# A change to a kernel

A Trainium2 kernel in Tile. Each change is traced through the code before it is run; then its result is given, and at the end why.

## The inputs

From the reference program:

~~~python
D_MODEL = 1024
BATCH = 1
SEQ = 2048
DEPTH = 2
DEC_BATCH = 8
DEC_SEQ = 1
PAST_LEN = 16384
PAGE_SIZE = 128
D_MIX = D_MODEL
BRANCH_W = D_MIX // 4
RET_HEADS = 4
RET_HEAD_DIM = BRANCH_W // RET_HEADS
HGRN_HEADS = 4
HGRN_HEAD_DIM = BRANCH_W // HGRN_HEADS
S5_CH_PER_GROUP = 16
S5_GROUPS = BRANCH_W // S5_CH_PER_GROUP
S5_STATE = 64
M2_HEAD_DIM = 64
M2_HEADS = BRANCH_W // M2_HEAD_DIM
M2_GROUPS = 2
M2_STATE = 64
M2_CONV = 4
M2_CONV_CH = BRANCH_W + 2 * M2_GROUPS * M2_STATE
CHUNK = 64
ROPE_BASE = 10000.0
EPS = 1e-6
EXP_CLIP = 60.0
PROJ_SIZES = (BRANCH_W, BRANCH_W, BRANCH_W, BRANCH_W,
              BRANCH_W, BRANCH_W, BRANCH_W, BRANCH_W,
              BRANCH_W, BRANCH_W,
              BRANCH_W, M2_CONV_CH, M2_HEADS)
PROJ_TOTAL = sum(PROJ_SIZES)
kernel_name = "hybrid_ret_hgrn2_s5_ssd_step"
_first_inputs = setup_inputs
_narrow_inputs = setup_inputs
~~~

The reference program's inputs, by name, type and shape:

~~~text
x_prompt: float32 [1, 2048, 1024]
x_sample: float32 [8, 1, 1024]
state_ret: float32 [2, 8, 4, 64, 64]
state_hgrn: float32 [2, 8, 4, 64, 64]
state_s5_re: float32 [2, 8, 16, 64]
state_s5_im: float32 [2, 8, 16, 64]
state_m2_ssm: float32 [2, 8, 4, 64, 64]
state_m2_conv: float32 [2, 8, 3, 512]
norm_w: float32 [2, 1024]
w_in: float32 [2, 1024, 3332]
ret_norm_w: float32 [2, 256]
hgrn_lb_logits: float32 [2, 256]
hgrn_norm_w: float32 [2, 256]
s5_A_re: float32 [2, 16, 64]
s5_A_im: float32 [2, 16, 64]
s5_log_dt: float32 [2, 16]
s5_B_re: float32 [2, 16, 64, 16]
s5_B_im: float32 [2, 16, 64, 16]
s5_C_re: float32 [2, 16, 16, 64]
s5_C_im: float32 [2, 16, 16, 64]
s5_D: float32 [2, 256]
s5_glu_w: float32 [2, 256, 256]
s5_glu_b: float32 [2, 256]
m2_conv_w: float32 [2, 4, 512]
m2_conv_b: float32 [2, 512]
m2_dt_bias: float32 [2, 4]
m2_A_log: float32 [2, 4]
m2_D: float32 [2, 4]
m2_norm_w: float32 [2, 256]
w_out: float32 [2, 1024, 1024]
final_norm_w: float32 [1024]
~~~

## The kernel

This version passes the check below. Parts that the changes do not touch are left out, as marked.

~~~python
import copy
import math
from contextlib import ExitStack
import numpy as np
import concourse.bass as bass
import concourse.tile as tile
from concourse import mybir
from concourse._compat import with_exitstack
F32 = mybir.dt.float32
F32R = mybir.dt.float32r
BF16 = mybir.dt.bfloat16
I32 = mybir.dt.int32
AF = mybir.ActivationFunctionType
ALU = mybir.AluOpType
AX = mybir.AxisListType
PSUM = bass.MemoryType.PSUM
DRAM = bass.MemoryType.DRAM
P = 128
D = 1024
KT = 8
TB = 512
WPRI = 100
SPRI = -100
DPRI = -50
MPRI = 0
NPRI = 50
SB = 1
SH = 0
DB = 0
DH = 0
GS = 'rpdmwf'
KS_LAST = (0, 2, 1, 3)
EPRI = 100
FPRI = 300
XPRI = 0
UV = ()
DW = 4
NWR = 6
NWH = 5
NXN = 2
NBIG = 10
NHALF = 10
NMIX = 8
NGP = 4
NMP = 4
NHN = 8
NACT = 2
EPS = 1e-6
E60 = math.exp(60.0)
PAST_LEN = 16384
ROPE_BASE = 10000.0
C_RQ, C_RV, C_GQ, C_GI, C_SU, C_SG, C_MZ, C_XBC, C_DT = 0, 512, 1024, 1536, 2048, 2304, 2560, 2816, 3328
PROJ = 3332
M_ID, M_TRI, M_STR, M_ONE, M_BLK, M_GS, M_S4, M_SB, M_GD, M_SEL, M_K8, M_R4, M_GM, M_D7, M_W = (
    0, 128, 256, 384, 512, 514, 516, 548, 580, 581, 709, 773, 901, 1413, 1429)
def rotary_tables(pos):
    half = 32
    inv = (1.0 / (np.float32(ROPE_BASE) ** (np.arange(half, dtype=np.float32) / np.float32(half)))).astype(np.float32)
    ang = (pos.astype(np.float32)[:, None] * inv[None, :]).astype(np.float32).astype(np.float64)
    return np.cos(ang), np.sin(ang)
def shape_constants(seq):
    h = np.arange(4, dtype=np.float64)
    log_gamma = np.log1p(-(2.0 ** (-5.0 - h)))
    t = np.arange(seq)
    cos, sin = rotary_tables(t)
    up = np.exp(log_gamma[None, :] * ((t % P) + 1)[:, None])
    dn = np.exp(log_gamma[None, :] * (P - 1 - t % P)[:, None]) * (64.0 ** -0.5)
    g = np.concatenate([up, dn], axis=1)
    rot = np.concatenate([g[:, :, None] * cos[:, None, :], g[:, :, None] * sin[:, None, :]], axis=1)
    rot = rot.reshape(seq, 512).astype(np.float32)
    cd, sd = rotary_tables(np.full((8,), PAST_LEN))
    gd = np.concatenate([np.ones(4), np.full(4, 64.0 ** -0.5)])
    rotd = np.concatenate([gd[None, :, None] * cd[:, None, :], gd[None, :, None] * sd[:, None, :]], axis=1)
    rotd = rotd.reshape(8, 512).astype(np.float32)
    m = np.zeros((P, M_W), np.float32)
    i = np.arange(P)
    m[:, M_ID : M_ID + P] = np.eye(P)
    m[:, M_TRI : M_TRI + P] = i[:, None] <= i[None, :]
    m[:, M_STR : M_STR + P] = i[:, None] > i[None, :]
    m[:, M_ONE : M_ONE + P] = 1.0
    m[:, M_BLK] = i < 64
    m[:, M_BLK + 1] = i >= 64
    for hd in range(4):
        m[:, M_GM + hd * P : M_GM + (hd + 1) * P] = np.exp(-log_gamma[hd] * P) * (i[:, None] <= i[None, :])
    for pr in range(2):
        m[:, M_GS + pr] = np.exp(log_gamma[2 * pr + i // 64] * P)
    m[:, M_D7 : M_D7 + 16] = (i[:, None] // 16 == 7) & (i[:, None] % 16 == np.arange(16)[None, :])
    m[:, M_S4 : M_S4 + 32] = (i // 4)[:, None] == np.arange(32)[None, :]
    m[:, M_SB : M_SB + 32] = (i // 4)[:, None] == (np.arange(32) // 4)[None, :]
    m[:, M_GD] = np.exp(log_gamma[(i // 4) % 4])
    m[:, M_K8 : M_K8 + 64] = 8.0 * (np.arange(64) + 1)[None, :]
# ... lines 92 to 101 stand in the diff
    nc = tc.nc
    V, G, S, T = nc.vector, nc.gpsimd, nc.scalar, nc.tensor
    E = lambda k: G if k in GS else V
    DEPTH = A["w_in"].shape[0]
    SEQ = A["x_prompt"].shape[1]
    NB = SEQ // TB
    x_in = A["x_prompt"][0]
    dbg = A.get("dbg")
    def pool(name, bufs, **kw):
        return ctx.enter_context(tc.tile_pool(name=name, bufs=bufs, **kw))
    cp = pool("const", 1)
    lp = pool("layer", 1)
    hnp = pool("hn", NHN)
    wrp = pool("wraw", NWR)
    whp = pool("whl", NWH)
    xnp = pool("xn", NXN)
    mxp = pool("mix", NMIX)
    bigp = pool("big", NBIG)
    halfp = pool("half", NHALF)
    u8p = pool("u8", 1)
    smp = pool("small", 2)
    gps = pool("gps", NGP, space=PSUM)
    mps = pool("mps", NMP, space=PSUM)
    drp = pool("dram", 1, space=DRAM)
    uid = [0]
    alt = [""]
    AB, AH = {"s": SB, "d": DB}, {"s": SH, "d": DH}
    def nm(s):
        uid[0] += 1
        return f"{s}_{uid[0]}"
    def big(shape=(P, 1024), dt=F32):
        if alt[0] and AB[alt[0]]:
            return smp.tile(list(shape), dt, name=nm("big"), tag="big" + alt[0], bufs=AB[alt[0]])
        return bigp.tile(list(shape), dt, name=nm("big"), tag="big")
    def half(shape=(P, 512), dt=F32):
        if alt[0] and AH[alt[0]]:
            return smp.tile(list(shape), dt, name=nm("half"), tag="half" + alt[0], bufs=AH[alt[0]])
        return halfp.tile(list(shape), dt, name=nm("half"), tag="half")
    def small(shape, tag, dt=F32, bufs=None):
        bufs = bufs or (1 if tag.startswith("d_") else 2)
        return smp.tile(list(shape), dt, name=nm(tag), tag=tag, bufs=bufs)
    class Scratch:
        def __init__(self, dt=F32):
            self.t, self.o = half(), 0
        def __call__(self, shape):
            n = int(np.prod(shape[1:]))
            v = self.t[: shape[0], self.o : self.o + n]
            self.o += n
            assert self.o <= 512
            if len(shape) > 2:
                names = " ".join(f"a{i}" for i in range(len(shape) - 1))
                v = v.rearrange(f"p ({names}) -> p {names}", **{f"a{i}": k for i, k in enumerate(shape[1:])})
            return v
    def junk():
        return smp.tile([P, 512], BF16, name=nm("junk"), tag="junk", bufs=1)
    def mbank():
        return mps.tile([P, 512], F32, name=nm("mb"), tag="mb")
    def ctile(shape, name, dt=F32):
        return cp.tile(list(shape), dt, name=name, tag=name)
    def ltile(shape, name, dt=F32, bufs=1):
        return lp.tile(list(shape), dt, name=nm(name), tag=name, bufs=bufs)
    mats = ctile([P, M_W], "mats")
    x_first = [big() for _ in range(4)]
    nw_rows = half([P, P])[0:8]
    with tc.high_priority(offset=2000):
        nc.sync.dma_start(x_first[0], x_in[0:P, :])
        nc.sync.dma_start(mats[:, 0:P], A["c_mats"][:, 0:P])
        nc.sync.dma_start(nw_rows, A["norm_w"][0].rearrange("(a p) -> a p", p=P))
        nc.sync.dma_start(x_first[1], x_in[P : 2 * P, :])
    with tc.high_priority(offset=XPRI):
# ... lines 172 to 178 stand in the diff
    strict = mats[:, M_STR : M_STR + P]
    ones = mats[:, M_ONE : M_ONE + P]
    blk2 = mats[:, M_BLK : M_BLK + 2]
    gM = mats[:, M_GM : M_GM + 512].rearrange("p (a r t) -> p a r t", a=2, r=2)
    hAs = [ctile([P, 2, P], f"hAb{i}") for i in range(2)]
    zbH, zbM = ctile([P, 2, TB], "zbH"), ctile([P, 2, TB], "zbM")
    hHs = [ctile([P, 2, P], f"hHb{i}") for i in range(2)]
    for z in [zbH, zbM] + hHs + hAs:
# ... lines 187 to 192 stand in the diff
            yield r, slice(64 * r, 64 * r + 64)
    def rsqrt(out, ss, n, inv):
        p = ss.shape[0]
        ms, xh, t = [small([P, 8], f"rs{i}")[:p, :n] for i in range(3)]
        V.tensor_scalar(ms, ss, inv, EPS, ALU.mult, ALU.add)
        V.tensor_scalar(xh, ss, -0.5 * inv, -0.5 * EPS, ALU.mult, ALU.add)
        V.tensor_scalar(out.bitcast(I32), ms.bitcast(I32), -0.5, 1597463007.0, ALU.mult, ALU.add)
        for _ in range(3):
            V.tensor_tensor(t, out, out, ALU.mult)
            V.tensor_tensor(t, t, xh, ALU.mult)
            V.scalar_tensor_tensor(out, t, 1.5, out, ALU.add, ALU.mult)
    x_mid = [drp.tile([SEQ, D], F32, name=f"xmid{i}", tag=f"xmid{i}") for i in range(DEPTH)]
    s5c = [[drp.tile([P, 1024], F32, name=f"s5c{i}_{j}", tag=f"s5c{i}_{j}") for j in range(7)] for i in range(DEPTH)]
    def s5_load(l, j):
        t = big()
        nc.sync.dma_start(t, s5c[l][j])
        return t
    hA = hH = hM = None
    carry = None
    convc = None
    class Layer:
        pass
    def load_layer(L):
        l = L.l
        rows = half([P, P])[0:56]
        A_ = A
        nc.sync.dma_start(rows[0:8], A_["norm_w"][l].rearrange("(a p) -> a p", p=P))
        nc.sync.dma_start(rows[8:10], A_["ret_norm_w"][l].rearrange("(a p) -> a p", p=P))
        nc.sync.dma_start(rows[10:12], A_["hgrn_norm_w"][l].rearrange("(a p) -> a p", p=P))
        nc.sync.dma_start(rows[12:14], A_["m2_norm_w"][l].rearrange("(a p) -> a p", p=P))
        nc.sync.dma_start(rows[14:18], A_["m2_conv_b"][l].rearrange("(a p) -> a p", p=P))
        nc.sync.dma_start(rows[18:34], A_["m2_conv_w"][l].rearrange("k (a p) -> (k a) p", p=P))
        nc.sync.dma_start(rows[34:36], A_["s5_glu_b"][l].rearrange("(a p) -> a p", p=P))
        nc.sync.dma_start(rows[36 : 36 + 2 * DEPTH], A_["hgrn_lb_logits"].rearrange("l (a p) -> (l a) p", p=P))
        nc.sync.dma_start(rows[40:48], A_["s5_A_re"][l].rearrange("(q r) p -> q (r p)", r=2))
        nc.sync.dma_start(rows[48:56], A_["s5_A_im"][l].rearrange("(q r) p -> q (r p)", r=2))
        if DEPTH == 1:
            nc.sync.dma_start(rows[38:40], A_["hgrn_lb_logits"].rearrange("l (a p) -> (l a) p", p=P))
        yield 4
        ps = mbank()
        T.transpose(ps[:, :56], rows, mats[:56, M_ID : M_ID + 56])
        vt = ltile([P, 56], "vt", bufs=2)
        V.tensor_copy(vt, ps[:, :56])
        L.vt = vt
        L.norm = vt[:, 0:8]
        L.ret_w, L.hgrn_w, L.m2_w = vt[:, 8:10], vt[:, 10:12], vt[:, 12:14]
        L.conv_b, L.conv_w, L.glu_b = vt[:, 14:18], vt[:, 18:34], vt[:, 34:36]
        L.are, L.aim = vt[:, 40:48], vt[:, 48:56]
        lbt = ltile([P, 4], "lbt", bufs=2)
        lb_calc(vt[:, 36 : 36 + 2 * DEPTH].rearrange("p (l a) -> p l a", a=2), l, lbt[:, 0:2], lbt[:, 2:4], P, 2)
        L.lb, L.olb = lbt[:, 0:2], lbt[:, 2:4]
        m2 = ltile([P, 12], "m2c", bufs=2)
        nc.sync.dma_start(m2[:, 0:4], A["m2_dt_bias"][l].partition_broadcast(P))
        nc.sync.dma_start(m2[:, 4:8], A["m2_A_log"][l].partition_broadcast(P))
        nc.sync.dma_start(m2[:, 8:12], A["m2_D"][l].partition_broadcast(P))
        S.activation(m2[:, 4:8], m2[:, 4:8], AF.Exp)
        V.tensor_scalar(m2[:, 4:8], m2[:, 4:8], -1.0, None, ALU.mult)
        L.dtb, L.mA, L.mD = m2[:, 0:4], m2[:, 4:8], m2[:, 8:12]
        L.ready = True
    def load_gw(L):
        gw = half([P, 2, 256])
        nc.sync.dma_start(gw, A["s5_glu_w"][L.l].rearrange("(k p) n -> p k n", p=P))
        return gw
    def cmul(outr, outi, ar, ai, br, bi, shape, neg_i=False):
        wide = int(np.prod(shape[1:])) >= 256
        e = E('w') if wide else V
        t2 = tmp_c(shape)
        V.tensor_tensor(outr, ar, br, ALU.mult)
        e.tensor_tensor(t2, ai, bi, ALU.mult)
        V.tensor_tensor(outr, outr, t2, ALU.subtract)
        t3, t4 = outi, tmp_c(shape)
        V.tensor_tensor(t3, ar, bi, ALU.mult)
        e.tensor_tensor(t4, ai, br, ALU.mult)
        if neg_i:
            names = " ".join(f"a{i}" for i in range(len(shape) - 1))
            fl = lambda t: t.rearrange(f"p {names} -> p ({names})") if len(shape) > 2 else t
            V.scalar_tensor_tensor(fl(outi), fl(t3), -1.0, fl(t4), ALU.mult, ALU.subtract)
        else:
            V.tensor_tensor(outi, t3, t4, ALU.add)
    def tmp_c(shape):
# ... lines 273 to 287 left out
    def exp_poly(out, x, n, scr):
        xc, k, acc = [scr([P, n]) for _ in range(3)]
        ki = scr([P, n]).bitcast(I32)
# ... lines 291 to 301 left out
    def sincos(sn, cn, hi, lo, shape, keep=True):
        n = tmp_c(shape)
        r = tmp_c(shape) if keep else hi
        V.tensor_tensor(n, hi, lo, ALU.add)
# ... lines 306 to 313 left out
        V.tensor_tensor(r, r, lo, ALU.add)
# ... lines 315 to 323 left out
    def s5_setup(L):
# ... lines 325 to 330 left out
        lv = ldt.rearrange("p (q r) -> p q r", r=2)
        ldq = sc([P, 8])
        V.tensor_copy(ldq[0:64], lv[0:64, :, 0])
        V.tensor_copy(ldq[64:128], lv[64:128, :, 1])
# ... lines 335 to 410 left out
        for ri, name in ((0, "s5_C_re"), (1, "s5_C_im")):
            for hf in range(2):
# ... lines 413 to 418 left out
                T.transpose(ps[:, :P], cin.rearrange("p a b -> p (a b)"), ident)
# ... lines 420 to 427 left out
        ps = mbank()
# ... lines 429 to 432 left out
        for hf in range(2):
# ... lines 434 to 437 left out
            G.memset(ctz, 0.0)
            G.memset(gtile[:, 1], 0.0)
# ... lines 440 to 444 left out
            q4 = slice(4 * hf, 4 * hf + 4)
# ... lines 446 to 450 left out
            for ri in range(2):
                bt = half()
                ps = mbank()
                for q in range(4):
                    T.transpose(ps[:, q * P : (q + 1) * P], ep[:, ri, q].rearrange("p m c -> p (m c)"), ident)
                S.copy(bt, ps)
# ... lines 457 to 485 left out
        for tt in range(4):
# ... lines 487 to 492 left out
    def norm_first(hn):
        ps = mbank()
# ... lines 495 to 498 left out
        for tt, xt in enumerate(x_first):
# ... lines 500 to 502 left out
            rss.append(rs)
        for tt, xt in enumerate(x_first):
            tsl = slice(tt * P, (tt + 1) * P)
            rs = rss[tt]
            V.tensor_scalar(xt, xt, rs, None, ALU.mult)
            for k4 in range(2):
                ps = mbank()
                for i in range(4):
                    kt = 4 * k4 + i
                    T.transpose(ps[:, i * P : (i + 1) * P], xt[:, kt * P : (kt + 1) * P], ident)
# ... lines 513 to 518 left out
    def norm_block(L, rows, rs, hn):
# ... lines 520 to 528 left out
        for k2 in range(KT // 2):
# ... lines 530 to 534 left out
            for j in range(2):
                kt = 2 * k2 + j
                ps = mbank()
                for tt in range(4):
                    T.transpose(ps[:, tt * P : (tt + 1) * P], xt[:, tt, j * P : (j + 1) * P], ident)
# ... lines 540 to 542 left out
                hn.append(h)
# ... lines 544 to 546 left out
    def gemm(lhs, w, c0, mode, evac, dec=None, tail=None, ks=(0, 1, 2, 3), late=False):
        n = 256 + (4 if tail is not None else 0)
        per = 2 if (mode == "T" and tail is None) else 1
# ... lines 550 to 553 left out
        def load(ki):
            k2 = ks[ki]
            with tc.high_priority(offset=WPRI):
# ... lines 557 to 562 left out
                S.copy(hl[:, 0, :, :n], raw[:, :, :n])
                V.tensor_tensor(hl[:, 1, :, :n], raw[:, :, :n], hl[:, 0, :, :n].bitcast(F32), ALU.subtract)
            hls.append(hl)
            raws.append(raw)
# ... lines 567 to 619 left out
    def gemm_wide(lhs, w, c0, evac, dec=None, ks=tuple(range(KT)), pre=None, lead=2):
# ... lines 621 to 623 left out
        def load(kt):
            with tc.high_priority(offset=WPRI):
# ... lines 626 to 628 left out
                S.copy(hl[:, 0, 0:512], raw[:, 0:512])
                V.tensor_tensor(hl[:, 1, 0:512], raw[:, 0:512], hl[:, 0, 0:512].bitcast(F32), ALU.subtract)
            raws.append(raw)
            hls.append(hl)
# ... lines 633 to 651 left out
        for tt in range(4):
# ... lines 653 to 665 left out
    def mix_store(B, kt0, srcs, wcol):
        for k2 in range(2):
            yield B.free(kt0 + k2)
            ps = mbank()
            for tt in range(4):
                T.transpose(ps[:, tt * P : (tt + 1) * P], srcs(tt)[:, k2 * P : (k2 + 1) * P], ident)
# ... lines 672 to 675 left out
    def head_post(ob, gate, og):
        sq = half([P, 4, 2, 64])
        S.activation(sq, ob, AF.Square)
# ... lines 679 to 682 left out
        V.tensor_tensor(og, ob, gate, ALU.mult)
# ... lines 684 to 713 left out
    def collect(total, f):
        st = {}
        def g(n, bank):
            if not st:
                st["t"], st["o"] = half()[0:8], 0
            t = st["t"][:, st["o"] : st["o"] + n]
            S.copy(t, bank[0:8, :n])
            for j in range(1, 4):
                V.tensor_tensor(t, t, bank[32 * j : 32 * j + 8, :n], ALU.add)
            st["o"] += n
            if st["o"] == total:
                f(st["t"][:, :total])
        return g
    class Dec:
        def __init__(self, L, src):
            self.L, self.l, self.src = L, L.l, src
            self.d = {n: dram([8, c], f"pd_{n}") for n, c in
                      (("q", 256), ("k", 256), ("rv", 256), ("rg", 256), ("gq", 256), ("gf", 256), ("gi", 256), ("gg", 256),
                       ("su", 256), ("sg", 256), ("mz", 256), ("xm", 256), ("xD", 256), ("dt", 4), ("dA", 4), ("o0", 256), ("o1", 256), ("o2", 256), ("o3", 256))}
# ... lines 733 to 754 left out
        def chunk(self, name):
            def two(a, b):
# ... lines 757 to 760 left out
            def rq(t):
                t1, t2, rotd = half()[0:8], half()[0:8], half()[0:8]
# ... lines 763 to 766 left out
                V.tensor_tensor(v4(t2), v4(t), tb[:, 1, :, None, :].to_broadcast([8, 8, 2, 32]), ALU.mult)
                V.tensor_tensor(v4(t)[:, :, 0, :], v4(t1)[:, :, 0, :], v4(t2)[:, :, 1, :], ALU.subtract)
                V.tensor_tensor(v4(t)[:, :, 1, :], v4(t1)[:, :, 1, :], v4(t2)[:, :, 0, :], ALU.add)
                two("q", "k")(t)
            def su(t):
                self.put("su", t)
# ... lines 773 to 812 left out
            f = {"rq": rq, "rv": two("rv", "rg"), "gf": two("gf", "gq"), "gi": two("gi", "gg"), "su": su, "sg": sg, "xbc": xbc, "mz": mz}[name]
            return lambda: self.hn, collect({"su": 256, "sg": 256, "mz": 260}.get(name, 512), f)
# ... lines 815 to 818 left out
        def update(self, state, out, decay, k, v32, q, extra=None):
            st, kv = big([P, 16, 64]), big([P, 16, 64])
            nc.sync.dma_start(st, state.rearrange("b h (x k) v -> (b h x) k v", k=16))
# ... lines 822 to 828 left out
            E('c').tensor_tensor(kv, k[:, :, None].to_broadcast(sh), v[:, 0:64][:, None, :].to_broadcast(sh), ALU.mult)
            if decay is None:
                decay = v[:, 64:65]
            if decay.shape[1] == 1:
                V.scalar_tensor_tensor(st, st, decay, kv, ALU.mult, ALU.add)
            else:
                V.tensor_tensor(st, st, decay[:, :, None].to_broadcast(sh), ALU.mult)
                V.tensor_tensor(st, st, kv, ALU.add)
            nc.sync.dma_start(out.rearrange("b h (x k) v -> (b h x) k v", k=16), st)
            E('c').tensor_tensor(kv, st, q[:, :, None].to_broadcast(sh), ALU.mult)
# ... lines 839 to 868 left out
        def mix_H(self):
# ... lines 870 to 880 left out
            q, fr, v = self.load("gq", "d_q", 128), self.load("gf", "d_f", 128), self.load("gi", "d_v32", 32)
# ... lines 882 to 917 left out
        def mix_S(self):
# ... lines 919 to 930 left out
            uv = self.d["su"].rearrange("b (q r c) -> r b q c", r=2, c=16)
# ... lines 932 to 951 left out
            for r in range(2):
                sl = slice(64 * r, 64 * r + 64)
# ... lines 954 to 960 left out
            for i in range(2):
                T.transpose(ps[0:64, i * P : (i + 1) * P], xn[:, i].rearrange("p b q -> p (b q)"), ident)
# ... lines 963 to 968 left out
            nc.sync.dma_start(ud[:, 0], self.d["su"])
# ... lines 970 to 1006 left out
        def out(self, hf, last):
            def f(t):
                cs = slice(hf * 512, hf * 512 + 512)
# ... lines 1010 to 1013 left out
                if last and hf == 1:
# ... lines 1015 to 1020 left out
                    for i in range(2):
                        fw = half()[0:8]
                        c2 = slice(i * 512, i * 512 + 512)
# ... lines 1024 to 1027 left out
    def gemm_A(L, B):
        w = A["w_in"][L.l]
        dec = B.dec and B.dec.chunk("rq")
        def rotate(ps, rt):
            t1, t2 = half(), half()
# ... lines 1033 to 1035 left out
            V.tensor_tensor(v4(t2), v4(ps), tb[:, 1, :, None, :].to_broadcast([P, 8, 2, 32]), ALU.mult)
            qk = half()
            E('r').tensor_tensor(v4(qk)[:, :, 0, :], v4(t1)[:, :, 0, :], v4(t2)[:, :, 1, :], ALU.subtract)
            E('r').tensor_tensor(v4(qk)[:, :, 1, :], v4(t1)[:, :, 1, :], v4(t2)[:, :, 0, :], ALU.add)
            return qk
        row = lambda tt: A["c_rot"][B.b * TB + tt * P : B.b * TB + (tt + 1) * P, :]
# ... lines 1042 to 1047 left out
        B.qk = lambda tt, i: qkw[tt][:, i * P : (i + 1) * P]
        B.rv, B.rg = big([P, 4, 256]), big([P, 4, 256])
        def ev2(tt, ps):
            S.copy(B.rv[:, tt, :], ps[:, 0:256])
            S.activation(B.rg[:, tt, :], ps[:, 256:512], AF.Silu)
        yield from gemm_wide(B.hn, w, C_RV, ev2, dec=B.dec and B.dec.chunk("rv"))
        yield from gemm_wide(B.hn, w, C_RQ, ev1, dec=dec, pre=pre1)
    def mix_A(L, B):
        nonlocal hA
        qfs, sms, obs, hold, ogs = {}, {}, {}, {}, []
        def trans(tt):
            ps = mbank()
            for i in range(4):
                T.transpose(ps[:, i * P : (i + 1) * P], B.qk(tt, i), ident)
            qfs[tt] = half()
            S.copy(qfs[tt], ps)
# ... lines 1064 to 1083 left out
            zi[2] += 1
            hn_ = hAs[zi[2] % 2]
            for p in range(2):
                for r, sl in halves():
                    V.scalar_tensor_tensor(hn_[sl, p, sl], hA[sl, p, sl], mats[sl, M_GS + p : M_GS + p + 1],
                                           sp[sl, p * 64 : (p + 1) * 64], ALU.mult, ALU.add)
            hA = hn_
        def inter(tt):
            if tt % 2 == 0:
                obs[tt // 2] = mbank()
            ob = obs[tt // 2]
            for p in range(2):
                oc = (tt % 2) * 256 + p * P
                T.matmul(ob[:, oc : oc + P], qfs[tt][:, p * P : (p + 1) * P], hold[tt][:, p, :], start=(tt % 2 == 0 and p == 0), stop=False)
        def mixed(tt):
            ob = obs[tt // 2]
            for p in range(2):
                oc = (tt % 2) * 256 + p * P
                for r in range(2):
                    h = 2 * p + r
                    for u in range(2):
                        T.matmul(ob[64 * u : 64 * u + 64, oc + r * 64 : oc + (r + 1) * 64], sms[tt][:, h * P + 64 * u : h * P + 64 * u + 64],
                                 B.rv[:, tt, h * 64 : (h + 1) * 64], start=False, stop=(tt % 2 == 1 and h == 3))
            if tt % 2 == 1:
                og = half([P, 4, 2, 64])
                head_post(ob.rearrange("p (t a v) -> p t a v", t=4, a=2),
                          B.rg[:, tt - 1 : tt + 1, :].rearrange("p x (b a v) -> p (x b) a v", b=2, a=2), og)
                ogs.append(og.rearrange("p t a v -> p (t a v)"))
        trans(0)
        for tt in range(5):
            yield 2
            if tt < 4:
                scores(tt)
            if tt > 0:
                mixed(tt - 1)
            if tt < 4:
                state(tt)
                inter(tt)
            if tt < 3:
                trans(tt + 1)
        yield 3
        yield from mix_store(B, 0, lambda tt: ogs[tt // 2][:, (tt % 2) * 256 : (tt % 2) * 256 + 256], L.ret_w)
        if B.last:
            save_heads("p_ret", B.l, hA)
    def gemm_H(L, B):
        w = A["w_in"][L.l]
        B.gq, B.gf, B.gk = big([P, 2, TB]), big([P, 2, TB]), big([P, 2, TB])
        def ev1(m, ps):
            S.activation(B.gf[:, m, :], ps, AF.Sigmoid)
            S.activation(B.gk[:, m, :], ps, AF.Sigmoid, scale=-1.0)
            ex = half()
            V.scalar_tensor_tensor(ex, B.gf[:, m, :], E60, B.gk[:, m, :], ALU.mult, ALU.min)
            V.scalar_tensor_tensor(B.gf[:, m, :], ex, L.lb[:, m : m + 1], B.gf[:, m, :], ALU.mult, ALU.add)
            V.tensor_scalar(B.gk[:, m, :], B.gk[:, m, :], L.olb[:, m : m + 1], None, ALU.mult)
        B.gi, B.gg = big([P, 4, 256]), big([P, 4, 256])
        if B.prev is None:
            yield from gemm(B.hn, w, C_GI, "T", lambda b2, ps: S.copy(B.gi[:, 2 * b2 : 2 * b2 + 2, :], ps), late=True)
            yield from gemm(B.hn, w, C_GI + 256, "T", lambda b2, ps: S.activation(B.gg[:, 2 * b2 : 2 * b2 + 2, :], ps, AF.Silu))
        dec = B.dec and B.dec.chunk("gf")
        yield from gemm(B.hn, w, C_GQ + 256, "F", ev1, dec=dec)
        yield from gemm(B.hn, w, C_GQ, "F", lambda m, ps: S.activation(B.gq[:, m, :], ps, AF.Silu), dec=dec)
        if B.prev is None:
            return
        dec = B.dec and B.dec.chunk("gi")
        def ev2(tt, ps):
            S.copy(B.gi[:, tt, :], ps[:, 0:256])
            S.activation(B.gg[:, tt, :], ps[:, 256:512], AF.Silu)
        yield from gemm_wide(B.hn, w, C_GI, ev2, dec=dec)
    def mix_H(L, B):
        nonlocal hH
        q, f, k = B.gq, B.gf, B.gk
        pr = big([P, 2, TB])
        E('p').tensor_tensor(pr, q, k, ALU.mult)
        V.tensor_tensor(q, q, f, ALU.mult)
        yield 2
        dps = mbank()
        for tt in range(4):
            for p in range(2):
                T.matmul(dps[:, tt * 4 + 2 * p : tt * 4 + 2 * p + 2], pr[:, p, tt * P : (tt + 1) * P], blk2, start=True, stop=True)
        dg = small([P, 4, 2, 2], "h_dg")
# ... lines 1164 to 1171 stand in the diff
            nb = TB // (2 * h)
            if l == 0:
                ntot = half([P, 2, nb])
            elif l < 3:
                if l == 1:
                    t12 = half([P, 384])
                ntot = (t12[:, 0:256] if l == 1 else t12[:, 256:384]).rearrange("p (a b) -> p a b", a=2)
            else:
                ntot = small([P, 2, nb], f"h_t{l}", bufs=1)
# ... lines 1181 to 1187 stand in the diff
                ps = mbank()
                for j in range(8):
                    for u in range(2):
                        su = slice(64 * u, 64 * u + 64)
                        T.matmul(ps[su, j * 64 : (j + 1) * 64], k[:, j // 4, (j % 4) * P + 64 * u : (j % 4) * P + 64 * u + 64],
                                 qz[:, :, j * 64 + 32 * u : j * 64 + 32 * u + 32], start=True, stop=True)
            else:
                for p in range(2):
                    ps = mbank()
                    for tt in range(4):
                        c = (p * 4 + tt) * 64
                        T.matmul(ps[0:64, tt * P : (tt + 1) * P], k[:, p, tt * P : tt * P + 64], qz[:, :, c : c + 64], start=True, stop=True)
                    pss.append(ps)
            for p in range(2):
                qv = q[:, p, :].rearrange("p (b two h) -> p b two h", two=2, h=h)
                kv = k[:, p, :].rearrange("p (b two h) -> p b two h", two=2, h=h)
                tv = tot[:, p, :].rearrange("p (b two) -> p b two", two=2)
                V.tensor_tensor(qv[:, :, 1, :], qv[:, :, 1, :], tv[:, :, 0:1].to_broadcast([P, nb, h]), ALU.mult)
                V.tensor_tensor(kv[:, :, 0, :], kv[:, :, 0, :], tv[:, :, 1:2].to_broadcast([P, nb, h]), ALU.mult)
                V.tensor_tensor(ntot[:, p, :], tv[:, :, 0], tv[:, :, 1], ALU.mult)
# ... lines 1208 to 1223 stand in the diff
            kps = mbank()
            for j in range(2):
                for p in range(2):
                    T.transpose(kps[:, j * 256 + p * P : j * 256 + (p + 1) * P], k[:, p, (t0 + j) * P : (t0 + j + 1) * P], ident)
            kTs.append(half())
            S.copy(kTs[-1], kps)
        for tt in range(4):
            yield 1
            t2, kT = tt % 2, kTs[tt // 2]
            if t2 == 0:
                ob = mbank()
            for p in range(2):
                oc = t2 * 256 + p * P
                T.matmul(ob[:, oc : oc + P], q[:, p, tt * P : (tt + 1) * P], hH[:, p, :], start=(t2 == 0 and p == 0), stop=False)
            for p in range(2):
                oc = t2 * 256 + p * P
# ... lines 1240 to 1246 stand in the diff
                for r, sl in halves():
                    c = p * P + 64 * r
                    T.matmul(sp[sl, p * 64 : (p + 1) * 64], kT[:, t2 * 256 + c : t2 * 256 + c + 64], B.gi[:, tt, c : c + 64],
                             start=True, stop=True)
            zi[1] += 1
            hn_ = hHs[zi[1] % 2]
            for p in range(2):
                for r, sl in halves():
                    c = slice(64 * r, 64 * r + 64)
                    V.scalar_tensor_tensor(hn_[sl, p, c], hH[sl, p, c], tot[sl, p, tt : tt + 1],
                                           sp[sl, p * 64 : (p + 1) * 64], ALU.mult, ALU.add)
            hH = hn_
            if t2 == 1:
                og = half([P, 4, 2, 64])
                head_post(ob.rearrange("p (t a v) -> p t a v", t=4, a=2),
                          B.gg[:, tt - 1 : tt + 1, :].rearrange("p x (b a v) -> p (x b) a v", b=2, a=2), og)
                ogs.append(og.rearrange("p t a v -> p (t a v)"))
        B.hdone = True
        yield 5
        yield from mix_store(B, 2, lambda tt: ogs[tt // 2][:, (tt % 2) * 256 : (tt % 2) * 256 + 256], L.hgrn_w)
        if B.last:
            save_heads("p_hgrn", B.l, hH)
    def gemm_S(L, B):
        w = A["w_in"][L.l]
        u = big([P, 4, 256])
        B.U = u8p.tile([P, 1024], F32, name=nm("U"), tag="u8")
        def ev1(b2, ps):
            S.copy(u[:, 2 * b2 : 2 * b2 + 2, :], ps)
            for tt in (2 * b2, 2 * b2 + 1):
                nc.sync.dma_start(B.U[32 * tt : 32 * tt + 32, :].rearrange("j (s c) -> j s c", s=4), u[:, tt, :])
        yield from gemm(B.hn, w, C_SU, "T", ev1, dec=B.dec and B.dec.chunk("su"))
        B.sg = big([P, 2, TB])
        yield from gemm(B.hn, w, C_SG, "F", lambda m, ps: S.activation(B.sg[:, m, :], ps, AF.Silu), dec=B.dec and B.dec.chunk("sg"))
    def mix_S(L, B):
        nonlocal carry
        U2 = big([P, 16, 64])
        S.copy(U2.rearrange("j g (s c) -> j s g c", s=4), B.U.rearrange("j (s g c) -> j s g c", s=4, g=16))
        yield 2
        uT = big([P, 16, 64])
        for hb in range(2):
            ps = mbank()
            for i in range(4):
                g = hb * 8 + 2 * i
                T.transpose(ps[:, i * P : (i + 1) * P], U2[:, g : g + 2, :].rearrange("p g x -> p (g x)"), ident)
            pv = ps.rearrange("p (i j r) -> p i r j", i=4, r=2)
            uv = uT[:, hb * 8 : hb * 8 + 8, :].rearrange("p (i a) j -> p i a j", a=2)
            for g2, sg in halves():
                for r, sl in halves():
                    (V.tensor_copy if 2 * r + g2 in UV else S.copy)(uv[sl, :, g2, :], pv[sg, :, r, :])
        binc = [s5_load(L.l, j).rearrange("p (a q x) -> p a q x", a=2, q=4) for j in range(2)]
        yield 3
        bre, bim = mbank(), mbank()
        for ri, bk in ((0, bre), (1, bim)):
            for q in range(8):
                for r in range(2):
                    T.matmul(bk[64 * r : 64 * r + 64, q * 64 : (q + 1) * 64], binc[q // 4][:, ri, q % 4, 64 * r : 64 * r + 64],
                             uT[:, 2 * q + r, :], start=True, stop=True)
        def s5_out(qh):
            tq, cq = big([P, 2, 4, P]), big([P, 2, 4, P])
            for hb in range(2):
                nc.sync.dma_start(tq[:, hb], s5c[L.l][2 + hb][:, 512 * qh : 512 * qh + 512].rearrange("p (g x) -> p g x", g=4))
                nc.sync.dma_start(cq[:, hb], s5c[L.l][4 + hb][:, 512 * qh : 512 * qh + 512].rearrange("p (g x) -> p g x", g=4))
            return tq, cq
        tcs = s5_load(L.l, 6).rearrange("p (a q j) -> p a q j", a=2, q=8)
        tc_ = tcs[:, 0].rearrange("p q j -> p (q j)")
        ts_ = tcs[:, 1].rearrange("p q j -> p (q j)")
        a, b_, c, d = half(), half(), half(), half()
        V.tensor_tensor(a, bre, tc_, ALU.mult)
        V.tensor_tensor(d, bre, ts_, ALU.mult)
        V.tensor_tensor(b_, bim, ts_, ALU.mult)
        V.tensor_tensor(c, bim, tc_, ALU.mult)
        E('s').tensor_tensor(a, a, b_, ALU.add)
        E('t').tensor_tensor(c, c, d, ALU.subtract)
        v3 = lambda t: t.rearrange("p (q j) -> p q j", q=8)
        gr, gi = v3(b_), v3(d)
        for dst, src, ci in ((gr, a, 0), (gi, c, 1)):
            for q in range(8):
                V.tensor_tensor_scan(dst[:, q, :], L.r8[:, q : q + 1].to_broadcast([P, 64]), src[:, q * 64 : (q + 1) * 64],
                                     carry[:, ci, q : q + 1], ALU.mult, ALU.add)
        X = big([P, 2, 8, 64])
        cn = small([P, 2, 8], "s5_carry")
# ... lines 1328 to 1332 left out
        E('f').tensor_tensor(f, gi, tcs[:, 1], ALU.mult)
        V.tensor_tensor(e, e, f, ALU.subtract)
        V.tensor_tensor(gr, gr, tcs[:, 1], ALU.mult)
        E('f').tensor_tensor(gi, gi, tcs[:, 0], ALU.mult)
        V.tensor_tensor(gr, gr, gi, ALU.add)
        for i, src in enumerate((e, gr)):
            V.tensor_copy(cn[:, i], src[:, :, 63])
            for r, sl in halves():
                S.copy(X[64 * i : 64 * i + 64, r, :, 1:64], src[sl, :, 0:63])
# ... lines 1342 to 1346 left out
        for qh in range(2):
# ... lines 1348 to 1355 left out
            for q2 in range(2):
                for r in range(2):
                    g4 = 2 * q2 + r
                    for i in range(2):
                        for hb in range(2):
                            q = 4 * hb + 2 * qh + q2
                            lhs = uT[:, 2 * q + r, :] if i else X[:, r, q, :]
                            T.matmul(ps[64 * hb : 64 * hb + 64, g4 * P : (g4 + 1) * P], lhs, (tq if i else cq)[:, hb, g4], start=(i == 0), stop=(i == 1))
            S.copy(Y[:, :, qh * 64 : qh * 64 + 64].rearrange("p t (g c) -> p g t c", g=4), ps.rearrange("p (g t c) -> p g t c", g=4, c=16))
# ... lines 1365 to 1367 left out
        for th in range(2):
            ps = mbank()
            for t in range(4):
                T.transpose(ps[:, t * P : (t + 1) * P], Y[:, 7 - 4 * th - t, :], ident)
            S.activation(gy.rearrange("p h (j t) -> p t h j", t=8)[:, 4 * th : 4 * th + 4], ps.rearrange("p (t h j) -> p t h j", t=4, h=2),
                         AF.Gelu_apprx_tanh)
        E('g').tensor_tensor(B.sg, B.sg, gy, ALU.mult)
        yield 2
        for mo in range(2):
# ... lines 1377 to 1385 left out
            E('l').tensor_tensor(mt[:, 1, :], sg, mt[:, 0, :].bitcast(F32), ALU.subtract)
# ... lines 1387 to 1410 left out
        B.xm, B.Bm, B.Cm = xc[0], xc[1][:, 0, :], xc[1][:, 1, :]
        B.mz = big([P, 4, 256])
        B.dtp = small([P, 4, 4], "m_dtp")
# ... lines 1414 to 1426 left out
        S.activation(ax, ax, AF.Exp, scale=-1.0)
# ... lines 1428 to 1437 left out
    def mix_M(L, B):
        nonlocal hM
        xm, Bm, cz = B.xm, B.Bm, zbM
        for g, sl in halves():
            S.copy(cz[sl, g, :], B.Cm[sl])
# ... lines 1443 to 1454 left out
        def masks(tt):
            mms[tt] = [half(dt=F32R) for _ in range(2)]
            for i in range(2):
                E('m').tensor_tensor(mms[tt][i].rearrange("p (h t) -> p h t", h=4), tri[:, None, :].to_broadcast([P, 4, P]),
# ... lines 1459 to 1470 left out
        def first(tt):
            tsl = slice(tt * P, (tt + 1) * P)
            tps = mbank()
            for j in range(2):
                T.transpose(tps[:, j * P : (j + 1) * P], xm[:, j, tsl], ident)
            T.transpose(tps[:, 256:384], Bm[:, tsl], ident)
            xb = half([P, 384])
            S.copy(xb, tps[:, 0:384])
# ... lines 1479 to 1488 left out
            lv = lm.rearrange("p (g h t) -> p g h t", g=2, h=2)
            V.tensor_tensor(lv, lv, cbm[:, :, None, :].to_broadcast([P, 2, 2, P]), ALU.mult)
# ... lines 1491 to 1494 left out
        def second(tt):
            nonlocal hM, ss, og2
            tsl = slice(tt * P, (tt + 1) * P)
            xb, xmT, lm, vv = w_.pop(tt)
            ob = mbank()
            for h in range(4):
                for u in range(2):
                    T.matmul(ob[64 * u : 64 * u + 64, h * 64 : (h + 1) * 64], lm[:, h * P + 64 * u : h * P + 64 * u + 64],
# ... lines 1503 to 1507 left out
            for g in range(2):
                T.matmul(ob[:, 256 + g * P : 256 + (g + 1) * P], cz[:, g, tsl], hM.rearrange("p a v -> p (a v)"), start=True, stop=True)
# ... lines 1510 to 1517 left out
            V.tensor_tensor(ogv, ob[:, 256:512].rearrange("p (h v) -> p h v", h=4),
                            ec[:, 0, tt, :][:, :, None].to_broadcast([P, 4, 64]), ALU.mult)
            V.tensor_tensor(og, og, ob[:, 0:256], ALU.add)
# ... lines 1521 to 1531 left out
            ogs.append(og)
        masks(0)
        for tt in range(5):
# ... lines 1535 to 1545 left out
    def out_proj(L, B, src, dst, last, parts=(0, 1)):
# ... lines 1547 to 1557 left out
        def evac(hf):
            cs = slice(hf * 256, hf * 256 + 256)
            def ev(b2, ps):
# ... lines 1561 to 1575 left out
                for h2 in (3, 0, 1, 2):
# ... lines 1577 to 1579 left out
                    nc.sync.dma_start(view(A["y_prompt"][0], slice(h2 * 256, h2 * 256 + 256)), x0)
            return ev
        def evac_wide(hf):
            cs = slice(hf * 512, hf * 512 + 512)
# ... lines 1584 to 1587 left out
            def ev(tt, ps):
# ... lines 1589 to 1605 left out
                for i in range(2):
                    view = lambda d, c: d[B.b * TB + (tt - 1 + i) * P : B.b * TB + (tt + i) * P, c]
                    for h2 in (1, 0):
                        c2 = slice(h2 * 512, h2 * 512 + 512)
# ... lines 1610 to 1626 left out
        else:
            gens = []
            for hf in range(4):
                if hf % 2 == 0:
                    dec = B.dec and B.dec.out(hf // 2, last)
                gens.append(gemm(B.mix, w, hf * 256, "T", evac(hf), dec=dec, ks=(0, 1, 3, 2), late=hf == 3))
            for g in gens[:2]:
                for k2 in range(3):
                    drain(B.st["ahm"[k2]])
                    next(g)
                    yield
            drain(B.st["s"])
# ... lines 1639 to 1647 left out
    def save_ssm(l):
        for g in range(2):
            nc.sync.dma_start(A["p_ssm"][l, 0, 2 * g : 2 * g + 2].rearrange("a n v -> n a v"), hM[64 * g : 64 * g + 64])
        ps = mbank()
        T.transpose(ps[:12, 0:P], convc.rearrange("p i m -> p (i m)"), ident)
# ... lines 1653 to 1655 left out
    def save_s5(l):
        ps = mbank()
        T.transpose(ps[:16, 0:P], carry.rearrange("p a q -> p (a q)"), ident)
# ... lines 1659 to 1662 left out
    def zeroed(t):
        G.memset(t, 0.0)
# ... lines 1665 to 1686 left out
    def spawn(lane, gen, pri=0, alt_="", most=9):
        st = Stream(gen, pri, alt_, most)
        lanes[lane].append(st)
        return st
    def front(names):
        out = []
        for n in names:
            while lanes[n] and lanes[n][0].done:
                lanes[n].pop(0)
            if lanes[n] and lanes[n][0].can() and lanes[n][0].ready <= clock[0]:
                out.append(lanes[n][0])
        return sorted(out, key=lambda st: st.ready)
    def tick():
        clock[0] += 1
        for names, most in (("msah", 2), ("defp", 1)):
            for st in front(names)[:most]:
                st.step()
    def drain(*streams):
        for _ in range(10000):
            left = [st for st in streams if st is not None and not st.done]
# ... lines 1707 to 1709 left out
            for n in lanes:
                while lanes[n] and lanes[n][0].done:
                    lanes[n].pop(0)
                if lanes[n] and any(st in left for st in lanes[n]) and lanes[n][0].can():
                    heads.append(lanes[n][0])
            assert heads
            min(heads, key=lambda st: st.ready).step()
# ... lines 1717 to 1728 left out
    for l in range(DEPTH):
        L = Layer()
        L.l, L.ready, L.s5_ready = l, False, False
        layers.append(L)
    blocks = []
    for i in range(nblk):
        B = Blk()
        B.l, B.b = i // NB, i % NB
        B.last = B.b == NB - 1
        B.L = layers[B.l]
        B.mix = [None] * 8
        B.prev = blocks[-1] if blocks else None
        blocks.append(B)
        B.hn, B.st, B.used = [], {}, set()
# ... lines 1743 to 1759 left out
    def begin(ph, B):
        B.st[ph] = spawn(ph, mixer(ph, B), most=9)
    def begin_dec(B, which):
        for ph in which:
            d = copy.copy(B.dec)
            d.wait = lambda: B.st["s"].done
            f = {"a": d.mix_A, "h": d.mix_H, "s": d.mix_S, "m": d.mix_M}[ph]
            B.st["d" + ph] = spawn("d" if ph in "am" else "e", f(), DPRI, "d")
        if "s" not in which:
            return
        def mix_all():
            yield lambda: all(B.st["d" + ph].done for ph in "ahms")
            yield from B.dec.mix_all()
        B.st["dO"] = spawn("f", mix_all(), DPRI, "d")
    def finish(B, *more, parts=(0, 1)):
        if not (B.l == DEPTH - 1 and B.last):
            drain(*B.st.values())
# ... lines 1777 to 1780 left out
    with tc.manual_schedule(engines={mybir.EngineType.PE}):
        B = blocks[0]
        B.hn = [hnp.tile([P, 2, TB], F32R, name=nm("hn"), tag="hn") for _ in range(KT)]
# ... lines 1784 to 1800 left out
        for i, B in enumerate(blocks):
            nxt = blocks[i + 1] if i + 1 < nblk else None
            if nxt is None:
                run(gemm_A(B.L, B))
                run(gemm_H(B.L, B))
                drain(*B.prev.st.values())
# ... lines 1807 to 1846 left out
            if B.b == 1 and B.l + 1 < DEPTH:
                load = spawn("p", load_layer(layers[B.l + 1]), SPRI, "s")
                def after(B):
                    C = blocks[blocks.index(B) + 1]
                    yield lambda: B.st["ds"].done and "a" in C.st and C.st["a"].done
# ... lines 1852 to 1860 left out
def kernel(**inputs):
# ... lines 1862 to 1865 left out
    rot, rotd, mats, lvl = shape_constants(seq)
    arrays, aps = {}, {}
    feed = {n: np.ascontiguousarray(inputs[n]) for n in _INS}
    feed.update(c_rot=rot, c_rotd=rotd, c_mats=mats, c_lvl=lvl)
# ... lines 1870 to 1881 left out
~~~

## The check

Each version is built for the chip and then run in the instruction-level simulator with its race detector on. The run must end, and the outputs must be finite and agree with the reference within bounds. A version can fail by a data race, a semaphore race, a deadlock, NaN or inf, wrong values, a read of memory that it has not written, or a refusal by the build. The simulator fills memory that was never written with NaN and refuses most reads of bytes that still belong to an earlier tile. Tile gives a tile its slot at its first write; tiles of one tag take their slots in the order in which the code first writes them, while other ready work may be reordered; a deadlock over slots is found when the kernel is built.

## Change 1, to the kernel above

~~~diff
--- before.py
+++ after.py
@@ -92,10 +92,10 @@
     m[:32, M_R4 : M_R4 + P] = np.arange(32)[:, None] == (i // 4)[None, :]
     m[:16, M_SEL : M_SEL + P] = np.arange(16)[:, None] == (i % 16)[None, :]
     lv = []
-    for l in range(7):
+    for l in range(6):
         hb = 1 << l
-        lo = np.arange(max(64 >> l, 1)) * 2 * hb
-        lv.append((i[:, None] >= lo[None, :]) & (i[:, None] < lo[None, :] + hb))
+        lo = np.arange(32 >> l) * 2 * hb
+        lv.append((i[:, None] % 64 >= lo[None, :]) & (i[:, None] % 64 < lo[None, :] + hb))
     return rot, rotd, m, np.concatenate(lv, axis=1).astype(np.int32)
 @with_exitstack
 def trunk_kernel(ctx: ExitStack, tc: tile.TileContext, A: dict):
@@ -172,7 +172,7 @@
         for tt in range(2, 4):
             nc.sync.dma_start(x_first[tt], x_in[tt * P : (tt + 1) * P, :])
     nc.sync.dma_start(mats[:, P:M_W], A["c_mats"][:, P:M_W])
-    lvl = ctile([P, 127], "lvl", I32)
+    lvl = ctile([P, 63], "lvl", I32)
     nc.sync.dma_start(lvl, A["c_lvl"])
     ident = mats[:, M_ID : M_ID + P]
     tri = mats[:, M_TRI : M_TRI + P]
@@ -187,6 +187,8 @@
         G.memset(z, 0.0)
     strict_r = ctile([P, P], "strict_r", F32R)
     V.tensor_copy(strict_r, strict)
+    id64 = ctile([P, 64], "id64")
+    V.tensor_tensor(id64, ident[:, 0:64], ident[:, 64:P], ALU.add)
     zi = [0, 0, 0]
     def halves():
         for r in range(2):
@@ -1164,8 +1166,9 @@
         V.tensor_copy(dg, dps[:, 0:16].rearrange("p (t a r) -> p t a r", t=4, a=2))
         st = [big([P, 8, P]) for _ in range(2)]
         for p in range(2):
-            E('d').tensor_tensor(st[p].rearrange("p (t r) x -> p t r x", r=2), ident[:, None, None, :].to_broadcast([P, 4, 2, P]),
-                            dg[:, :, p, :][:, :, :, None].to_broadcast([P, 4, 2, P]), ALU.mult)
+            G.memset(st[p][64:128, :, 64:128], 0.0)
+            E('d').tensor_tensor(st[p][:, :, 0:64].rearrange("p (t r) x -> p t r x", r=2), id64[:, None, None, :].to_broadcast([P, 4, 2, 64]),
+                            dg[:, :, p, :][:, :, :, None].to_broadcast([P, 4, 2, 64]), ALU.mult)
         tot = f
         for l in range(7):
             h = 1 << l
@@ -1181,7 +1184,8 @@
             qz = zbH
             for r, sl in halves():
                 S.copy(qz[sl, r, :].rearrange("p (b h) -> p b h", h=h), q[sl].rearrange("p a (b two h) -> p (a b) two h", two=2, h=h)[:, :, 1, :])
-            stv = [t.rearrange("p c (b two h) -> p c b two h", two=2, h=h)[:, :, :, 1, :] for t in st]
+            if l < 6:
+                stv = [t[:, :, 0:64].rearrange("p c (b two h) -> p c b two h", two=2, h=h)[:, :, :, 1, :] for t in st]
             yield 2
             pss = []
             if l < 6:
@@ -1208,16 +1212,14 @@
             tot = ntot
             if l < 6:
                 nu = 32 // h
-                lo = 128 - (128 >> l)
-                for u in range(2):
-                    su = slice(64 * u, 64 * u + 64)
-                    mv = lvl[su, lo + nu * u : lo + nu * u + nu][:, None, :, None].to_broadcast([64, 8, nu, h])
-                    for p in range(2):
-                        V.copy_predicated(stv[p][su, :, nu * u : nu * u + nu, :], mv,
-                                          ps[su, p * 256 : p * 256 + 256].rearrange("p (c b h) -> p c b h", c=8, h=h))
+                lo = 64 - (64 >> l)
+                mv = lvl[:, lo : lo + nu][:, None, :, None].to_broadcast([P, 8, nu, h])
+                for p in range(2):
+                    V.copy_predicated(stv[p], mv, ps[:, p * 256 : p * 256 + 256].rearrange("p (c b h) -> p c b h", c=8, h=h))
             else:
                 for p in range(2):
-                    S.copy(st[p][0:64, :, 64:128], pss[p][0:64].rearrange("p (c x) -> p c x", c=8))
+                    S.copy(st[p][0:64, :, 64:128], st[p][0:64, :, 0:64])
+                    S.copy(st[p][0:64, :, 0:64], pss[p][0:64].rearrange("p (c x) -> p c x", c=8))
         yield 3
         ogs, kTs = [], []
         for t0 in (0, 2):
@@ -1240,7 +1242,7 @@
                 for r in range(2):
                     h = 2 * p + r
                     for u in range(2):
-                        T.matmul(ob[64 * u : 64 * u + 64, oc + r * 64 : oc + (r + 1) * 64], st[p][:, tt * 2 + r, 64 * u : 64 * u + 64],
+                        T.matmul(ob[64 * u : 64 * u + 64, oc + r * 64 : oc + (r + 1) * 64], st[p][:, tt * 2 + r, 64 - 64 * u : 128 - 64 * u],
                                  B.gi[:, tt, h * 64 : (h + 1) * 64], start=False, stop=(t2 == 1 and h == 3))
             sp = mbank()
             for p in range(2):
~~~

### Trace

**Step 1. Hunks in order.**
- `shape_constants`: `lv` has 6 levels instead of 7. Level l has `32 >> l` columns, and its rows are tested modulo 64.
- `lvl` const tile shrinks from [P,127] to [P,63] int32.
- New const tile `id64` [P,64] F32, a VectorE sum of the two halves of `ident`.
- `mix_H`, setup of `st` (tag big, two tiles): a GpSimd memset of rows 64:128, columns 64:128. The diagonal product now covers only columns 0:64, with `id64`.
- `stv`: views over columns 0:64, built only for l < 6.
- Evacuation, l < 6: one 128-partition `copy_predicated` per p instead of two 64-partition ones, with a new `lo`. For l = 6 there are two ScalarE copies per p.
- Intra-chunk matmul: the stationary columns become `64 - 64 * u : 128 - 64 * u`.

**Step 2. Mask table widths.** Does the new offset index the new table? The widths 32, 16, 8, 4, 2, 1 sum to 63, which matches `ctile([P, 63], "lvl", I32)`. `lo = 64 - (64 >> l)` gives 0, 32, 48, 56, 60, 62 for l = 0..5. Each equals the sum of the preceding widths. At l = 5 the slice is `lvl[:, 62:63]`, the last column. The feed takes `c_lvl=lvl` from the same function, though the lines that declare its DRAM tensor (1870 to 1881) are left out. Level 6 never read its mask column in the old code, because the reading branch is `if l < 6`.

**Step 3. Mask values.** The old u=1 slice at level l, column nu+b, selected rows from (nu+b)·2h = 64 + 2hb up to that plus h. The new column b selects rows with i % 64 in [2hb, 2hb+h), so rows 64..127 get the same set. Trial l = 2, h = 4, nu = 8, b = 3: the old u=1 column 11 picks rows 88..91, and the new column 3 picks i % 64 in 24..27, rows 24..27 and 88..91. Rows 24..27 are what old u=0 column 3 picked. Both halves match.

**Step 4. `id64`.** Row s of `ident` has its one at column s. The sum of columns 0:64 and 64:128 puts a one at s % 64. Both inputs start at partition 0 in SBUF, so the two-quadrant hazard is absent. `mats[:, 0:P]` is written by the early DMA and `ident` is bound before this line; Tile orders the read after the load. Space: `lvl` drops from 508 to 252 bytes and `id64` adds 256, so the total is again 508.

**Step 5. Diagonal set-up.** `'d'` is in `GS = 'rpdmwf'`, so the product runs on GpSimd. Its operands are `id64`, `dg` and `st[p]`, all in SBUF. The output `st[p][:, :, 0:64]` split by (t r) is [P,4,2,64], and both inputs broadcast to that shape. Row s, chunk c gets `dg` at column s % 64. For s < 64 this is query s; for s ≥ 64, column s-64 stands for query s. The rest of columns 0:64 becomes zero, as masked accumulation needs.

The memset touches different bytes from the product. It is now the first write of each `st` tile. The order remains st[0] and then st[1], on the same engine, so the slot order of tag big is unchanged.

**Step 6. The levels, by hand.** Does `ps` line up with the compact view? The matmul writes `ps[su, j*64 : (j+1)*64]` with j = 4p+tt. Its moving operand is `qz[:, :, j*64 + 32*u : ... + 32]`, giving columns (r, 32 queries). For fixed p, columns p*256..p*256+255 are (tt, r, 32), so c = 2tt + r and 32 = nu·h.
- l = 0: h = 1, nu = 32. `stv` is [P,8,32,1] over odd columns; `mv` and data have the same shape.
- l = 3: h = 8, nu = 4. `stv` is [P,8,4,8]; the column for b=1 starts at 24, query 24 on upper rows and 88 on lower rows. For u=1 the 32 queries come from queries 64..127, so this agrees.
- l = 5: h = 32, nu = 1. `stv` is columns 32:64, shape [P,8,1,32].

Both u loops of eight matmuls fill all 128 rows and 512 columns, so the wider read meets no unwritten PSUM. Output and mask start at partition 0, the data is the only PSUM tensor input, and the output is 4-byte. The old `copy_predicated` had the same number of dims. VectorE reads the bank while PE wrote it earlier; Tile makes that dependency per bank.

**Step 7. Stale `stv` at l = 6.** Is it read? The only use is under `if l < 6`, so the retained l=5 views are harmless.

**Step 8. Level 6 moves.** `st[p][0:64, :, 64:128]` receives the upper diagonal block from columns 0:64. Then columns 0:64 of rows 0:64 receive `pss[p]`. Is the block overwritten before it is moved? The move comes first in code, both copies are ScalarE, and the overlap is a write after a read of tracked bytes; Tile's access history carries the dependency. The move also waits on VectorE's last predicated write through the same history. Source and destination bytes of the move are disjoint.

`pss[p][0:64]` holds (tt, r, 64 queries) from `qz[:, :, c : c + 64]`, matching `(c x)` with c=8, x=64. Rows 64:128 of that bank are unwritten this time, but the slice excludes them.

**Step 9. Final matmul.** u = 0 takes columns 64:128: rows 0:64 hold the diagonal block for queries 0..63, and rows 64:128 hold the memset zeros. u = 1 takes columns 0:64: rows 0:64 hold keys 0..63 against queries 64..127, and rows 64:128 hold their own diagonal block. Trial tt = 3, r = 1, u = 1: chunk 7, columns 0:64, output rows 64:128. The output rows are the right queries and the contraction rows still match `B.gi[:, tt, ...]`. All four quadrants of the tile are written before this read. Shapes K=128, M=64, N=64, the start/stop flags and the output bank are unchanged, so the accumulation group keeps its bits.

**Step 10. Schedule.** PE order is manual, but no PE instruction is added or moved. The extra ScalarE copies need no new slot; the `pss` banks are released after the second copy, which depends only on the first and on finished matmuls. No cycle arises.

**Step 11. Weighing.** No fault was found. The riskiest new access is the in-place rotation at l = 6, where a wrong order would destroy the upper diagonal block. It is closed by the copy `S.copy(st[p][0:64, :, 64:128], st[p][0:64, :, 0:64])` standing first in code, an order that Tile's access history keeps. Residual doubt lies in unseen uses of `lvl` and in how the builder lowers the wider predicated copy. The forecast is a pass.

Verdict before the run: it passes the check (chance of passing: 91 in 100).

### Result

The version passed the check. It also gave the right result on a Trainium2 chip.

## Why change 1 passed

A near version failed with a data race:

~~~text
PsumBankConflict: PSUM bank conflict (core 0): PE WRITE(mb_309_1773) and the earlier PE WRITE(mb_309_1773) both use PSUM bank 1, partitions 64-95, and nothing orders them: the earlier instruction is PE instruction #742 and engine PE is only synchronized with PE instructions through #704. PSUM collision: two Tensor Engine matmuls from different row tiles (stationary operands at SBUF partitions 64 and 0, tiling mode 64x64) write the same PSUM bank quadrant (partitions 64-127 and 64-127) without ordering. The PE array runs different row tiles of one tiling mode concurrently; on trn2 this is NRT error 1004 (PSUM_COLLISION) at 4 or more fp32 columns per matmul and silently wrong sums at 1-2 colum [cut]
~~~

From that version to this one:

~~~diff
--- before.py
+++ after.py
@@ -1167,4 +1167,5 @@
         st = [big([P, 8, P]) for _ in range(2)]
         for p in range(2):
+            G.memset(st[p][64:128, :, 64:128], 0.0)
             E('d').tensor_tensor(st[p][:, :, 0:64].rearrange("p (t r) x -> p t r x", r=2), id64[:, None, None, :].to_broadcast([P, 4, 2, 64]),
                             dg[:, :, p, :][:, :, :, None].to_broadcast([P, 4, 2, 64]), ALU.mult)
@@ -1218,5 +1219,6 @@
             else:
                 for p in range(2):
-                    S.copy(st[p][0:64, :, 64:128], pss[p][0:64].rearrange("p (c x) -> p c x", c=8))
+                    S.copy(st[p][0:64, :, 64:128], st[p][0:64, :, 0:64])
+                    S.copy(st[p][0:64, :, 0:64], pss[p][0:64].rearrange("p (c x) -> p c x", c=8))
         yield 3
         ogs, kTs = [], []
@@ -1240,7 +1242,7 @@
                 for r in range(2):
                     h = 2 * p + r
-                    for u, sk, x in ((0, 0, 0), (1, 64, 0), (1, 0, 64)):
-                        T.matmul(ob[64 * u : 64 * u + 64, oc + r * 64 : oc + (r + 1) * 64], st[p][sk : sk + 64, tt * 2 + r, x : x + 64],
-                                 B.gi[sk : sk + 64, tt, h * 64 : (h + 1) * 64], start=False, stop=(t2 == 1 and h == 3))
+                    for u in range(2):
+                        T.matmul(ob[64 * u : 64 * u + 64, oc + r * 64 : oc + (r + 1) * 64], st[p][:, tt * 2 + r, 64 - 64 * u : 128 - 64 * u],
+                                 B.gi[:, tt, h * 64 : (h + 1) * 64], start=False, stop=(t2 == 1 and h == 3))
             sp = mbank()
             for p in range(2):
~~~

The place most easily broken is the intra-chunk product into `ob`. The u=1 output needs keys 0..63 and keys 64..127. The compact layout keeps both diagonal 64-blocks in columns 0:64, and the near version put the block of keys 0..63 against queries 64..127 in columns 64:128, so the two blocks for u=1 stood in different columns.

The near version took these as two K=64 matmuls, `(1, 64, 0), (1, 0, 64)`, with stationary operands starting at partitions 64 and 0. Both wrote output rows 64:128 of one bank. Its message names exactly that: two row tiles, tiling mode 64x64, partitions 64-127, nothing ordering them. The rule, in the message and in the Trainium skill's PSUM page, is that different row tiles may not write one bank and quadrant at the same time.

This version contracts over all 128 partitions in one matmul, `st[p][:, tt * 2 + r, 64 - 64 * u : 128 - 64 * u]`, so there is only one row tile. That needs two full stationary blocks. For u=1, columns 0:64 hold `pss[p]` above and the lower diagonal block below. For u=0, columns 64:128 hold the moved upper block above and zeros below, from `G.memset(st[p][64:128, :, 64:128], 0.0)`. The move `S.copy(st[p][0:64, :, 64:128], st[p][0:64, :, 0:64])` stands before the overwrite, and Tile's access history keeps that order.

The trace in hindsight. The forecast was right. Step 9 decided it: it followed each stationary block and noted K=128. It treated that shape as merely unchanged and never named the row-tile hazard that the full height avoids; step 11 ranked the rotation of step 8 as riskiest instead. The recount agrees: 32+16+8+4+2+1 = 63 mask columns, and 508 bytes before against 252 + 256 after. Step 2 rested partly on the left-out DRAM declaration of `c_lvl`, and step 11 left open unseen uses of `lvl` and the lowering of the wider predicated copy. The simulator pass and the right result on the chip settle these for this version.

To carry over. When a block-packed operand is compacted, check that matmuls accumulating into one PSUM bank and quadrant still share a row tile: splitting K=128 into halves at partitions 0 and 64 makes two. If the full height is kept, check that every stationary row is written, zeros included.
